# A change to a kernel

A Trainium2 kernel in raw Bass. Each change is traced through the code before it is run; then its result is given, and at the end why.

## The inputs

From the reference program:

~~~python
D_MODEL = 1024
BATCH = 1
SEQ = 512
DEPTH = 4
DEC_BATCH = 8
DEC_SEQ = 1
PAST_LEN = 512
PAGE_SIZE = 128
N_MIXERS = 3
N_RET_LAYERS = (DEPTH + 2) // 3
N_POOL_LAYERS = (DEPTH + 1) // 3
N_DSA_LAYERS = DEPTH // 3
RET_HEADS = 4
RET_KEY_DIM = D_MODEL // RET_HEADS
RET_VAL_DIM = 2 * RET_KEY_DIM
RET_CHUNK = 128
RET_IN = 2 * RET_HEADS * RET_KEY_DIM + 2 * RET_HEADS * RET_VAL_DIM
POOL_WINDOWS = (2, 4, 8, 16)
POOL_GROUP_DIM = D_MODEL // len(POOL_WINDOWS)
POOL_HIST = max(POOL_WINDOWS) - 1
ATTN_HEADS = 8
ATTN_HEAD_DIM = D_MODEL // ATTN_HEADS
IDX_HEADS = 4
IDX_DIM = 64
IDX_SCALE = (IDX_HEADS ** -0.5) * (IDX_DIM ** -0.5)
TOPK_MAX = 256
DSA_Q_BLOCK = 16
DSA_IN = 3 * D_MODEL + IDX_HEADS * IDX_DIM + IDX_DIM + IDX_HEADS
FFN_DIM = -(-8 * D_MODEL // (3 * 256)) * 256
ROPE_THETA = 10000.0
LN_EPS = 1e-5
DEEPNORM_ALPHA = (2.0 * DEPTH) ** 0.25
DEEPNORM_BETA = (8.0 * DEPTH) ** -0.25
kernel_name = "hybrid_retention_pool_dsa_decoder_step"
def setup_inputs(seed: int = 0) -> dict:
    key = jax.random.key(seed)
    ks = jax.random.split(key, 24)
    n_pages = PAST_LEN // PAGE_SIZE
    n_used = DEC_BATCH * n_pages
    n_phys = n_used + (n_used + 3) // 4
    def nrm(k, shape, scale):
        return jax.random.normal(k, shape, F32) * scale
    hv = RET_HEADS * RET_VAL_DIM
    return {
        "x_prompt": nrm(ks[0], (BATCH, SEQ, D_MODEL), 1.0),
        "x_sample": nrm(ks[1], (DEC_BATCH, DEC_SEQ, D_MODEL), 1.0),
        "state_ret": nrm(ks[2], (N_RET_LAYERS, DEC_BATCH, RET_HEADS, RET_KEY_DIM, RET_VAL_DIM), 0.5),
        "state_pool": nrm(ks[3], (N_POOL_LAYERS, DEC_BATCH, POOL_HIST, D_MODEL), 1.0),
        "cache_k": nrm(ks[4], (N_DSA_LAYERS, n_phys, PAGE_SIZE, ATTN_HEADS, ATTN_HEAD_DIM), 1.0),
        "cache_v": nrm(ks[5], (N_DSA_LAYERS, n_phys, PAGE_SIZE, ATTN_HEADS, ATTN_HEAD_DIM), 1.0),
        "cache_kidx": nrm(ks[6], (N_DSA_LAYERS, n_phys, PAGE_SIZE, IDX_DIM), 1.0),
        "page_table": jax.random.permutation(ks[7], n_phys)[:n_used].reshape(DEC_BATCH, n_pages).astype(jnp.int32),
        "ret_w_in": nrm(ks[8], (N_RET_LAYERS, D_MODEL, RET_IN), D_MODEL ** -0.5),
        "ret_norm_g": 1.0 + nrm(ks[9], (N_RET_LAYERS, hv), 0.02),
        "ret_w_out": nrm(ks[10], (N_RET_LAYERS, hv, D_MODEL), hv ** -0.5 * DEEPNORM_BETA),
        "pool_w_grp": nrm(ks[11], (N_POOL_LAYERS, len(POOL_WINDOWS), POOL_GROUP_DIM, POOL_GROUP_DIM),
                          POOL_GROUP_DIM ** -0.5 * DEEPNORM_BETA),
        "pool_scale": 1.0 + nrm(ks[12], (N_POOL_LAYERS, D_MODEL), 0.02),
        "dsa_w_in": nrm(ks[13], (N_DSA_LAYERS, D_MODEL, DSA_IN), D_MODEL ** -0.5),
        "dsa_w_out": nrm(ks[14], (N_DSA_LAYERS, D_MODEL, D_MODEL), D_MODEL ** -0.5 * DEEPNORM_BETA),
        "ffn_w_in": nrm(ks[15], (DEPTH, D_MODEL, 2 * FFN_DIM), D_MODEL ** -0.5),
        "ffn_w_out": nrm(ks[16], (DEPTH, FFN_DIM, D_MODEL), FFN_DIM ** -0.5 * DEEPNORM_BETA),
        "ln_g": 1.0 + nrm(ks[17], (DEPTH, 2, D_MODEL), 0.02),
        "ln_b": nrm(ks[18], (DEPTH, 2, D_MODEL), 0.02),
    }
def setup_inputs(seed=0):
    import zlib
    import numpy as np
    out = dict(_drawn_inputs(seed))
    spreads = {}
    factors = {'ret_norm_g': 8.0, 'pool_scale': 8.0}
    for name, (base, spread) in spreads.items():
        noise = np.random.default_rng([zlib.crc32(name.encode()), seed]).standard_normal(out[name].shape)
        drawn = base * np.exp(spread * noise) if base else spread * noise
        out[name] = __import__('jax').numpy.asarray(drawn.astype(out[name].dtype))
    for name, factor in factors.items():
        out[name] = (out[name] * factor).astype(out[name].dtype)
    return out
~~~

## The kernel

This version passes the check below. Parts that the changes do not touch are left out, as marked.

~~~python
from contextlib import ExitStack
import numpy as np
import concourse.bass as bass
from concourse import mybir
P = 128
D = 1024
DC = D // P
SEQ = 512
NB = 8
T = SEQ + NB
HALF = T // 2
QT = SEQ // P
# ... lines 13 to 15 left out
RH, RK, RV = 4, 256, 512
# ... lines 17 to 19 left out
AH, AD = 8, 128
IH, ID = 4, 64
# ... lines 22 to 30 left out
ASCALE = float(AD) ** -0.5
# ... lines 32 to 38 left out
U32 = mybir.dt.uint32
# ... lines 40 to 60 left out
PER = {
# ... lines 62 to 75 left out
    "kv": dict(d_raw=4, rot=2, d_rope=6, qa_h=2, qa_l=2, k_hi=2, k_lo=2, ks_cp=4, kk_tp=2, vv_tp=2, kn_cp=4, vn_cp=4,
               vv_hi=2, vv_lo=2, kv_out=128, s_mm=8, s_sc=8, nmx=8, p_exp=8, p_rc=8, p_n=8, p_tp=8, p_hi=8, p_lo=8,
               pv=2, o_hi=2, o_lo=2),
# ... lines 79 to 103 left out
class Marks:
# ... lines 105 to 110 left out
        for stage, passes, units in STAGES:
# ... lines 112 to 120 left out
    def here(self, stage, i=0):
        per, first = self.per(stage), self.first[stage]
        def at(name, k):
            name = SHARED.get(name, name)
            return self.sem[name], i * per.get(name, 0) + (first[name] + k)
        return at
# ... lines 127 to 130 left out
    def slot(self, stage, i, k):
# ... lines 132 to 162 left out
SC_AT = [0, 0, 2 * P, 5 * P]
BIAS_AT = [0, P, 3 * P, 6 * P]
# ... lines 165 to 178 left out
def trunk(nc, A, O):
    with ExitStack() as ctx:
        marks = Marks(nc, ctx)
        S = marks.sem
        V, C, G, M = nc.vector, nc.scalar, nc.gpsimd, nc.tensor
# ... lines 184 to 186 left out
        x_h = sb("x_h", [P, DC, T], F32R)
        x_l = sb("x_l", [P, DC, T], F32R)
# ... lines 189 to 202 left out
        ps = ctx.enter_context(nc.psum_tensor("ps", [P, 8, 512], F32))
        def view(buf, start, a, b):
            return buf[:, start:start + a * b].rearrange("p (a b) -> p a b", a=a)
# ... lines 206 to 235 left out
        d_raw, d_f, d_t = view(wf, 0, 2, T), view(wf, 1040, 2, T), wf[:, 2080:2600]
        rl = view(wf, 2600, 2, SEQ)
        kn, vn = view(wf, 2600, QT, P), view(wf, 3112, QT, P)
        pe_ = view(wf, 3624, 2, SEQ)
        dtab, itab = view(wf, 6240, 2, T), view(wf, 7280, 2, T)
        bias, sc = wf[:, 8320:9600], wf[:, 9600:10752]
        rotm, roti, causal = wf[:, 10752:10880], wf[:, 10880:11008], wf[:, 11008:11136]
        kvs = wf[:, 11136:11392].rearrange("p (w d) -> p w d", w=2)
        qs_d, ks_d, vs_d = (wf[:, 11392 + 64 * n:11456 + 64 * n].rearrange("p (h b) -> p h b", h=AH) for n in range(3))
        qi_h, qi_l = view(rr, 8320, 2, T), view(rr, 9360, 2, T)
        ki_h, ki_l = rr[:, 10400:10920], rr[:, 10920:11440]
        q_h, q_l = view(rr, 0, AH, T), view(rr, AH * T, AH, T)
        qa_h, qa_l, ka_h, ka_l = (rr[:, 8320 + n * T:8840 + n * T] for n in range(4))
        va_h, va_l = view(rr, 10400, QT, P), view(rr, 10912, QT, P)
        p_h, p_l = view(rr, 11424, 2, SEQ), view(rr, 12448, 2, SEQ)
        o_h, o_l = q_h, q_l
# ... lines 252 to 255 left out
        dmx, dnm, dsm, drc = (tiny[:, 32 + 4 * n:36 + 4 * n] for n in range(4))
# ... lines 257 to 265 left out
        idx_u, row, part = (wf[0:NB, 4660 + P * n:4660 + P * (n + 1)] for n in range(3))
        far, far_new, rows = wf[0:NB, 5044:5172], wf[0:NB, 5172:5173], wf[:, 5174:5182]
# ... lines 268 to 276 left out
        def halves(ap):
            return ap.rearrange("p (h t) -> p h t", h=2)
# ... lines 279 to 334 left out
        def split_hi(act, stage, i, k):
            n, m = slot_of(stage, i, k), columns(stage, i, k)
            if kind_of(stage) == "ret":
                turn = (marks.unit(stage, i, k) // 4 + 1) * 16
            else:
                turn = (i * (marks.where[stage][1] // 4) + ((marks.unit0[stage] + k) // 4 + 1)) * 16
            act.wait_ge(S[f"w_in{n}"], turn)
            C.activation(whole(stage, k, w_h[:, n % 2, 0:m]), landed(stage, k, n, m), ACT.Copy).then_inc(S["w_hi"], 1)
        def split_lo(dve, stage, i, k):
# ... lines 344 to 348 left out
        def split_next(which, eng, stage, i, k):
            then = marks.next_unit(stage, i, k, 2)
            if then:
                if which is split_hi:
                    eng.wait_ge(*unit_mark("mm", stage, i, k))
                which(eng, *then)
        def multiply(pe, stage, i, k, rhs_h, rhs_l, cs, part=None):
            n = slot_of(stage, i, k)
            part = part or range(cs)
            if part[0] == 0:
                pe.wait_ge(*unit_mark("w_lo", stage, i, k))
            wh = w_h[:, n % 2, :].rearrange("p (c n) -> p c n", n=P)
            wl = w_l[:, n % 2, :].rearrange("p (c n) -> p c n", n=P)
            for c in part:
                for lhs, rhs, term in ((wh, rhs_h, 0), (wh, rhs_l, 1), (wl, rhs_h, 2)):
                    for b, cols in enumerate(prompt_halves()):
                        mm = M.matmul(ps[:, 2 * (n % 2) + b, 0:HALF], lhs[:, c, :], rhs[:, c, cols],
                                      start=(c == 0 and term == 0), stop=(c == cs - 1 and term == 2))
            if part[-1] == cs - 1:
                mm.then_inc(S["mm"], 1)
        def multiply_half(pe, stage, i, k, rhs_h, rhs_l, cs, b):
# ... lines 370 to 373 left out
            cols = prompt_halves()[b]
# ... lines 375 to 405 left out
        def three(out, lhs_h, lhs_l, rhs_h, rhs_l, start=True, stop=True):
            M.matmul(out, lhs_h, rhs_h, start=start, stop=False)
            M.matmul(out, lhs_h, rhs_l, start=False, stop=False)
            return M.matmul(out, lhs_l, rhs_h, start=False, stop=stop)
        def apart(eng):
            eng.wait_ge(S["tiny_c"], 2)
        def carry(eng):
            eng.sem_inc(S["carried"], 1)
# ... lines 414 to 456 left out
        def _(pool):
# ... lines 458 to 460 left out
            def ret(stage):
# ... lines 462 to 464 left out
                def head(ap, i, b=None):
# ... lines 466 to 548 left out
            def kv_out(stage, n):
                past = marks.here("past" + stage[2:])
                for i in range(n):
                    at = marks.here(stage, i)
                    for q in range(2):
# ... lines 554 to 557 left out
                        for w, (name, src, few) in enumerate((("kn_cp", kn, 6), ("vn_cp", vn, 7))):
                            pool.wait_ge(*at(name, 2 * q + 2))
                            cols = bass.ds(i * (2 * AD) + q * AD, AD)
# ... lines 561 to 613 left out
        def _(act):
# ... lines 615 to 625 left out
            def ret(stage):
# ... lines 627 to 630 left out
                def before_gates(i):
# ... lines 632 to 637 left out
                    def raw_qk(n):
                        if i:
                            act.wait_ge(*marks.here(stage, i - 1)("ot", n + 1))
                        C.activation(halves(raw[:, n]), acc[slot_of(stage, i, n) % 2], ACT.Copy,
                                     scale=1.0 if n < 2 else RK ** -0.5).then_inc(S["raw_qk"], 1)
# ... lines 643 to 650 left out
                    def kn_hi(t):
                        act.wait_ge(*at("kt", t // 2 + 1))
                        C.activation(kn_h[:, t], ps[:, 4 + t // 2, (t % 2) * RK:(t % 2 + 1) * RK], ACT.Copy,
                                     scale=hc(i, t, t + 1)).then_inc(S["kn_hi"], 1)
# ... lines 655 to 669 left out
                    def gate_hi(i, t):
                        act.wait_ge(*marks.here(stage, i)("gate_m", t + 1))
                        cols = slice(t * P, (t + 1) * P) if t < QT else slice(SEQ, T)
# ... lines 673 to 779 left out
            def d_copy(at, k, stage, i, unit, slot):
                act.wait_ge(*unit_mark("mm", stage, i, unit))
                C.activation(halves(d_raw[:, slot]), acc[unit % 2], ACT.Copy).then_inc(S["d_raw"], 1)
# ... lines 783 to 803 left out
            def queries(stage):
                at = marks.here(stage)
                def point(n):
# ... lines 807 to 812 left out
                    elif n == 3:
                        act.wait_ge(*at("ki_w", 1))
                        C.activation(wcol, ps[0:32, 6, 301:302], ACT.Copy, scale=float(D)).then_inc(S["wcol"], 1)
                        C.activation(rel[:, PAST:PAST + 1], ps[0:32, 6, 300:301], ACT.Relu, scale=float(D)
# ... lines 817 to 823 left out
                        C.activation(rel[:, 0:PAST], ps[0:32, 6, :], ACT.Relu).then_inc(S["rel"], 1)
                    elif n == 15:
                        act.wait_ge(*at("sc_mm", 1))
                        C.activation(scs[:, 0:PAST], ps[0:NB, 7, :], ACT.Copy).then_inc(S["sc_cp"], 1)
                        C.activation(scs[:, PAST:PAST + 1], ps[0:NB, 6, 0:1], ACT.Copy).then_inc(S["sc_cp"], 1)
                for k in range(8):
                    act.wait_ge(*at("d_rope", 3 * (k - 2) + 3))
                    d_copy(at, k, stage, 0, k, k % 2)
                    split_next(split_hi, act, stage, 0, k)
                    point(2 * k)
                    act.wait_ge(*at("d_rope", 3 * k + 3))
# ... lines 835 to 875 stand in the diff
                C.activation(sm[:, 0:TOPK], ps[0:64, 4, 0:TOPK], ACT.Copy).then_inc(S["b64"], 1)
                C.activation(sm[:, TOPK:TOPK + 1], ps[0:64, 7, 303:304], ACT.Copy).then_inc(S["b64"], 1)
                act.wait_ge(*at("smx", 2))
                C.activation(sm, sm, ACT.Exp, bias=smc[:, 1:2], scale=ASCALE, accum_out=smc[:, 2:3]).then_inc(S["sm_e"], 1)
                act.wait_ge(*at("osum", 2))
                C.activation(o_h[:, :, SEQ:T], osum.rearrange("p b h -> p h b"), ACT.Copy).then_inc(S["o_hi"], 1)
            def p_hi(at, m, t):
                w = (t + 1) * P
                act.wait_ge(*at("p_tp", m + 1))
                C.activation(p_h[:, t % 2, 0:w], ps[:, 4 + t, 0:w], ACT.Copy).then_inc(S["p_hi"], 1)
            def up(stage, n):
                for i in passes(act, n):
                    at = marks.here(stage, i)
                    for q in range(2):
                        act.wait_ge(*unit_mark("mm", stage, i, 2 * q))
                        C.activation(halves(sil[:, q]), acc[0], ACT.Silu).then_inc(S["sil"], 1)
                        split_next(split_hi, act, stage, i, 2 * q)
                        split_next(split_hi, act, stage, i, 2 * q + 1)
# ... lines 894 to 904 left out
            def norm(stage, which):
# ... lines 906 to 908 left out
                for c in range(DC):
                    act.wait_ge(*at("ln_e", c + 1))
                    col = which * DC + c
                    def affine(to):
                        return C.activation(to[:, c, :], ln_e[:, c], ACT.Identity, scale=lncol[:, 0, col:col + 1],
                                            bias=lncol[:, 1, col:col + 1])
# ... lines 915 to 955 left out
        def _(dve):
# ... lines 957 to 986 left out
            def ret(stage):
# ... lines 988 to 990 left out
                def before_gates(i):
# ... lines 992 to 1014 left out
                    def v_lo(n):
                        dve.wait_ge(*at("v_hi", n + 1))
                        if n < VC:
                            cols = slice(n * P, (n + 1) * P)
# ... lines 1019 to 1057 left out
                    def gate(i, t):
# ... lines 1059 to 1061 left out
                        cols, n = (slice(t * P, (t + 1) * P), P) if t < QT else (slice(SEQ, T), NB)
                        V.tensor_tensor(sg[:, :, cols], view(ps[:, OT_BANK[t]], 0, VC, n), sg[:, :, cols], ALU.mult
                                        ).then_inc(S["gate_m"], 1)
                    def gate_lo(i, t):
                        dve.wait_ge(*marks.here(stage, i)("gate_hi", t + 1))
                        cols = slice(t * P, (t + 1) * P) if t < QT else slice(SEQ, T)
# ... lines 1068 to 1190 left out
            def pooling(stage):
# ... lines 1192 to 1210 left out
                for g, w in enumerate(WINDOWS):
# ... lines 1212 to 1214 left out
                    for l in range(g + 1):
                        to, sh, n = win[l % 2], 2 ** l, done[0]
# ... lines 1217 to 1224 left out
                    win_op(n, lambda: V.scalar_tensor_tensor(dd[:, :, 16:SEQ], last[:, :, 16:SEQ], 1.0 / w,
                                                             xs[:, :, 16:SEQ], ALU.mult, ALU.subtract))
                    win_op(0, lambda: V.tensor_tensor(dd[:, :, 0:16], last[:, :, 0:16], table, ALU.mult))
                    dve.wait_ge(*at("pl_hist", 2))
                    past = ps[:, 6 + g // 2, (g % 2) * 240:(g % 2) * 240 + 240].rearrange("p (c b t) -> p c b t", c=2, b=NB)
                    for c in range(2):
                        win_op(0, lambda: V.tensor_reduce(dd[:, c, SEQ:T], past[:, c, :, HIST - w + 1:HIST], AX.X, ALU.add))
                    n = done[0]
                    win_op(n, lambda: V.tensor_tensor(dd[:, :, 0:16], dd[:, :, 0:16], xs[:, :, 0:16], ALU.subtract))
                    win_op(0, lambda: V.tensor_tensor(dd[:, :, SEQ:T], dd[:, :, SEQ:T], xd, ALU.add))
                    n = done[0]
                    win_op(n, lambda: V.scalar_tensor_tensor(dd[:, :, SEQ:T], dd[:, :, SEQ:T], 1.0 / w, xd, ALU.mult,
                                                             ALU.subtract))
                    assert done[0] == POOL_OPS[g], done
                    dve.wait_ge(*at("d_hi", g + 1))
                    V.tensor_tensor(d_l[:, 2 * g:2 * g + 2], dd, d_h[:, 2 * g:2 * g + 2].bitcast(F32), ALU.subtract
                                    ).then_inc(S["d_lo"], 1)
# ... lines 1242 to 1251 stand in the diff
            def index(stage):
                at = marks.here(stage)
                dve.wait_ge(*at("tab_in", 80))
                for k in range(4):
                    split_next(split_lo, dve, stage, 0, k)
                    if k < 3:
                        d_rotate(at, k, itab, k % 2, k % 2)
                        dve.wait_ge(*at("d_rope", 3 * k + 3))
                        keep = qi_d[:, k] if k < 2 else ki_d
                        V.tensor_copy(keep, d_f[:, k % 2, SEQ:T]).then_inc(S["sv_i"], 1)
                        dve.wait_ge(*at("d_hi", k + 1))
                        hi, lo = (qi_h[:, k, :], qi_l[:, k, :]) if k < 2 else (ki_h, ki_l)
                        V.tensor_tensor(lo, d_f[:, k % 2], hi.bitcast(F32), ALU.subtract).then_inc(S["d_lo"], 1)
                dve.wait_ge(*at("ki_cp", 4))
                for n in range(12):
                    t, h = n // 4 + 1, n % 4
                    w, to, ev = (t + 1) * P, SC_AT[t], (t - 1) * 5 + h
# ... lines 1269 to 1272 left out
                    else:
                        dve.wait_ge(*at("sc", ev))
                        V.scalar_tensor_tensor(sc[:, to:to + w], rl[:, n % 2, 0:w], wi[:, t, h:h + 1], sc[:, to:to + w],
                                               ALU.mult, ALU.add).then_inc(S["sc"], 1)
# ... lines 1277 to 1280 left out
            def queries(stage):
# ... lines 1282 to 1314 left out
                for k in range(8):
# ... lines 1316 to 1321 left out
                    V.tensor_tensor(q_l[:, k], d_f[:, k % 2], q_h[:, k].bitcast(F32), ALU.subtract).then_inc(S["q_lo"], 1)
                    for r in range(6):
                        pick(6 * k + r)
                V.tensor_copy(bias[:, 0:P], causal).then_inc(S["bias"], 1)
                dve.wait_ge(*at("pick", 96))
                for t in range(1, QT):
                    w = (t + 1) * P
                    V.tensor_scalar(bias[:, BIAS_AT[t]:BIAS_AT[t] + w], sc[:, SC_AT[t]:SC_AT[t] + w], 0.5 * GONE, -BIG,
                                    ALU.is_gt, ALU.mult).then_inc(S["bias"], 1)
                dve.wait_ge(*at("bias", 4))
            def attend(stage, n):
                dve.wait_ge(*marks.here(stage)("kv_out", 0))
                late = marks.here("past" + stage[2:])
                dve.wait_ge(*late("sc_cp", 0))
                def select(op):
                    r = op // 3
                    if op % 3 == 0:
                        if r:
                            dve.wait_ge(*late("sp_pick", op))
                        V.max(mx8[0:NB], scs).then_inc(S["sp_pick"], 1)
                    elif op % 3 == 1:
                        dve.wait_ge(*late("sp_pick", op))
                        V.max_index(idx_u[:, 8 * r:8 * r + 8].bitcast(U32), mx8[0:NB], scs).then_inc(S["sp_pick"], 1)
                    else:
                        dve.wait_ge(*late("sp_pick", op))
                        V.match_replace(scs, mx8[0:NB], scs, GONE).then_inc(S["sp_pick"], 1)
                def find_rows():
                    dve.wait_ge(*late("sp_pick", 3 * ROUNDS))
                    V.tensor_copy(part, idx_u.bitcast(U32)).then_inc(S["row"], 1)
                    V.tensor_scalar(far_new, scs[:, PAST:PAST + 1], 0.5 * GONE, -BIG, ALU.is_gt, ALU.mult
                                    ).then_inc(S["row"], 1)
                    dve.wait_ge(*late("row", 1))
                    V.tensor_scalar(far, part, float(PAST), -BIG, ALU.is_ge, ALU.mult).then_inc(S["row"], 1)
                    V.tensor_scalar(row, part, float(PAST - 1), base[:, 0:1], ALU.min, ALU.add).then_inc(S["row"], 1)
                    for j in range(1, PAGES):
                        dve.wait_ge(*late("row", 2 * j + 2))
                        V.tensor_scalar(idx_u, part, float(j * P), base[:, j:j + 1], ALU.is_ge, ALU.mult
# ... lines 1359 to 1412 stand in the diff
                                ks_d.rearrange("p h b -> p b h"), ALU.mult).then_inc(S["pr"], 1)
                V.memset(pz, 0.0).then_inc(S["pz"], 1)
                for b in range(NB):
                    dve.wait_ge(*at(f"kp_in{b}", 16))
                    dve.wait_ge(*at("qc", b + 1))
                    keys = picked[b].rearrange("p (a n) -> p a n", a=2)
                    V.tensor_tensor(keys, keys, ps[:, 2 * (b % 2):2 * (b % 2) + 2, :], ALU.mult).then_inc(S["kmm"], 1)
                    dve.wait_ge(*at("kmm", b + 1))
                    V.tensor_reduce(sp_[:, b * AH:(b + 1) * AH], picked[b].rearrange("p (h d) -> p h d", h=AH), AX.X, ALU.add
                                    ).then_inc(S["kr_v"], 1)
                dve.wait_ge(*at("s64", 1))
                dve.wait_ge(*at("b64", 2))
                V.tensor_tensor(sm[:, 0:TOPK], ps[0:64, 6, 0:TOPK], sm[:, 0:TOPK], ALU.add).then_inc(S["sm"], 1)
                V.scalar_tensor_tensor(sm[:, TOPK:TOPK + 1], ps[0:64, 7, 0:1], float(D), sm[:, TOPK:TOPK + 1],
                                       ALU.mult, ALU.add).then_inc(S["sm"], 1)
# ... lines 1428 to 1430 left out
                V.tensor_scalar(smc[:, 1:2], smc[:, 0:1], -ASCALE, None, ALU.mult).then_inc(S["smx"], 1)
                dve.wait_ge(*at("sm_e", 1))
                V.reciprocal(smc[:, 3:4], smc[:, 2:3]).then_inc(S["sm_n"], 1)
                dve.wait_ge(*at("sm_n", 1))
                V.tensor_scalar(sm, sm, smc[:, 3:4], None, ALU.mult).then_inc(S["sm_n"], 1)
                dve.wait_ge(*at("sm_n", 2))
                V.tensor_scalar(dg, ident[0:64, 0:64], sm[:, TOPK:TOPK + 1], None, ALU.mult).then_inc(S["dg"], 1)
# ... lines 1438 to 1441 left out
                V.scalar_tensor_tensor(osum, view(ps[:, 7], 64, NB, AH), float(D), vs_d.rearrange("p h b -> p b h"),
                                       ALU.mult, ALU.mult).then_inc(S["osum"], 1)
# ... lines 1444 to 1456 left out
            def p_lo(at, m, t):
                w = (t + 1) * P
                dve.wait_ge(*at("p_hi", m + 1))
                V.tensor_tensor(p_l[:, t % 2, 0:w], ps[:, 4 + t, 0:w], p_h[:, t % 2, 0:w].bitcast(F32), ALU.subtract
                                ).then_inc(S["p_lo"], 1)
# ... lines 1462 to 1546 left out
        def _(pe):
            def turn(out, src, n):
                return M.transpose(out, src, ident[0:n, 0:n])
# ... lines 1550 to 1559 left out
            def ret(stage):
# ... lines 1561 to 1587 left out
                for i in range(RH):
# ... lines 1589 to 1625 left out
                    def turn_outputs(i, t, free):
# ... lines 1627 to 1630 left out
                        for c in range(VC):
                            if t < QT:
                                mm = turn(ps[:, OT_BANK[t], c * P:(c + 1) * P], normed(t)[:, c * P:(c + 1) * P], P)
                            else:
                                rows = ident[0:36, 0:64].rearrange("p (j g) -> p g j", j=2)[:, 0:NB // 2]
                                mm = M.matmul(ps[:, OT_BANK[t], c * NB:(c + 1) * NB], normed(t)[0:36, c * P:(c + 1) * P],
                                              rows, start=True, stop=True)
# ... lines 1638 to 1736 left out
            def pooling(stage):
# ... lines 1738 to 1745 left out
                for c in range(DC):
                    mm = turn(ps[:, 6 + c // 4, (c % 4) * n:(c % 4 + 1) * n], hist[0:n, c * P:(c + 1) * P], n)
                    if c % 4 == 3:
                        mm.then_inc(S["pl_hist"], 1)
                for g in range(4):
                    pe.wait_ge(*unit_mark("w_lo", stage, 0, g))
                    pe.wait_ge(*at("d_lo", g + 1))
                    pe.wait_ge(*(at("y_sc", 2 * g) if g else at("z_add", 0)))
                    slot = slot_of(stage, 0, g) % 2
                    wh, wl = (w[:, slot, 0:512].rearrange("p (c n) -> p c n", c=2) for w in (w_h, w_l))
                    for m in range(2):
                        for b, cols in enumerate(prompt_halves()):
                            for c in range(2):
                                to = slice(m * P, (m + 1) * P)
# ... lines 1760 to 1768 stand in the diff
                pe.wait_ge(*at("z_add", 0))
                multiply_first(pe, stage, x_h, x_l)
                pe.wait_ge(*at("tab_in", 80))
                for k in range(4):
                    if k >= 2:
                        pe.wait_ge(*at("d_raw", k - 1))
                        multiply(pe, stage, 0, k, x_h, x_l, DC)
                    if k < 3:
                        pe.wait_ge(*at("d_raw", k + 1))
                        if k:
                            pe.wait_ge(*at("d_rope", 3 * k))
                        rotate(at, k, roti, k % 2)
                pe.wait_ge(*at("d_rope", 9))
                pe.wait_ge(*at("d_raw", 4))
                for t in range(QT):
                    turn(ps[:, 6, t * P:(t + 1) * P], d_raw[:, 1, t * P:(t + 1) * P], P)
                    turn(ps[:, 7, P + t * ID:P + (t + 1) * ID], d_f[0:ID, 0, t * P:(t + 1) * P], ID)
                turn(ps[0:NB, 7, 0:P], d_raw[:, 1, SEQ:T], P)
                turn(ps[0:NB, 7, 384:448], d_f[0:ID, 0, SEQ:T], ID).then_inc(S["wi_tp"], 1)
                pe.wait_ge(*at("d_lo", 3))
                for n in range(12):
                    t, h = n // 4 + 1, n % 4
                    rows, tile = slice(ID * (h % 2), ID * (h % 2) + ID), slice(t * P, (t + 1) * P)
                    w = (t + 1) * P
                    pe.wait_ge(*(at("rl", n - 3) if n >= 4 else at("ki_cp", 4)))
                    three(ps[:, 4 + n % 4, 0:w], qi_h[rows, h // 2, tile], qi_l[rows, h // 2, tile], ki_h[rows, 0:w],
                          ki_l[rows, 0:w]).then_inc(S["s_idx"], 1)
            def queries(stage):
                at = marks.here(stage)
                def point(n):
# ... lines 1799 to 1829 left out
                    elif n == 15:
                        pe.wait_ge(*at("rel", 2))
                        pe.wait_ge(*at("lw", 1))
                        M.matmul(ps[0:NB, 7, :], lw, rel[:, 0:PAST], start=True, stop=True)
                        M.matmul(ps[0:NB, 6, 0:1], lw, rel[:, PAST:PAST + 1], start=True, stop=True
                                 ).then_inc(S["sc_mm"], 1)
                pe.wait_ge(*at("rl", 0))
                for k in range(8):
                    pe.wait_ge(*at("d_raw", k - 1))
                    multiply(pe, stage, 0, k, x_h, x_l, DC)
                    point(2 * k)
                    pe.wait_ge(*at("d_raw", k + 1))
                    pe.wait_ge(*at("d_rope", 3 * k))
                    rotate(at, k, rotm, k % 2)
                    point(2 * k + 1)
            def attend(stage, n):
                pieces = [(0, range(0, 4)), (0, range(4, 8)), (1, range(0, 2)), (1, range(2, 4))]
                pe.wait_ge(*marks.here(stage)("d_raw", 0))
# ... lines 1848 to 1898 stand in the diff
                    mm = three(ps[:, 4, t * P:(t + 1) * P], va_h[:, j], va_l[:, j], p_h[:, t % 2, j * P:(j + 1) * P],
                               p_l[:, t % 2, j * P:(j + 1) * P], j == 0, j == t)
                return mm
            def past(stage):
                at = marks.here(stage)
                def spread_q(b):
                    if b >= 2:
                        pe.wait_ge(*at("kmm", b - 1))
                    for h in range(AH):
                        mm = M.matmul(ps[:, 2 * (b % 2) + h // 4, (h % 4) * AD:(h % 4 + 1) * AD],
                                      qs_d[:, h, b:b + 1].to_broadcast([P, P]), ident[:], start=True, stop=True)
# ... lines 1910 to 1912 left out
                pe.wait_ge(*at("o_lo", 0))
                M.matmul(ps[0:64, 4, 0:TOPK], expand, far, start=True, stop=True)
                pe.wait_ge(*at("pr", 1))
                M.matmul(ps[0:64, 7, 0:1], prod, avg[:, 0:1], start=True, stop=True)
                M.matmul(ps[0:64, 7, 303:304], expand, far_new, start=True, stop=True).then_inc(S["b64_mm"], 1)
# ... lines 1918 to 1920 left out
                turn(ps[0:64, 6, 0:TOPK], sp_, P).then_inc(S["s64"], 1)
                pe.wait_ge(*at("dg", 1))
                turn(ps[:, 6, 0:64], sm[:, 0:TOPK], 64)
                M.matmul(ps[:, 7, 64:128], avg[0:64, :], dg, start=True, stop=True).then_inc(S["pt_t"], 1)
# ... lines 1925 to 2077 left out
~~~

## The check

Each version is built for the chip and then run in the instruction-level simulator with its race detector on. The run must end, and the outputs must be finite and agree with the reference within bounds. A version can fail by a data race, a semaphore race, a deadlock, NaN or inf, wrong values, a read of memory that it has not written, or a refusal by the build. The simulator fills memory that was never written with NaN and refuses most reads of bytes that still belong to an earlier tile.

## Change 1, to the kernel above

~~~diff
--- before.py
+++ after.py
@@ -835,41 +835,48 @@
                     C.activation(q_h[:, k, :], d_f[:, k % 2], ACT.Copy).then_inc(S["q_hi"], 1)
                     point(2 * k + 1)
             def attend(stage, n):
-                for i in range(n):
+                def key_row(g):
+                    at, q = marks.here(stage, g // 2), g % 2
+                    act.wait_ge(*at("d_rope", 3 * q))
+                    d_copy(at, 0, stage, g // 2, 2 * q, 0)
+                    split_next(split_hi, act, stage, g // 2, 2 * q)
+                def query(g):
+                    at, q = marks.here(stage, g // 2), g % 2
+                    act.wait_ge(*at("s_mm", 4 * q))
+                    C.activation(qa_h.rearrange("p (o t) -> p o t", o=1), q_h[:, g:g + 1, :], ACT.Copy).then_inc(S["qa_h"], 1)
+                key_row(0)
+                query(0)
+                for g in range(2 * n):
+                    i, q = g // 2, g % 2
                     at = marks.here(stage, i)
-                    for q in range(2):
-                        head = bass.ds(i * 2 + q, 1) if not isinstance(i, int) else slice(2 * i + q, 2 * i + q + 1)
-                        act.wait_ge(*at("d_rope", 3 * q))
-                        d_copy(at, 0, stage, i, 2 * q, 0)
-                        split_next(split_hi, act, stage, i, 2 * q)
-                        apart(act)
-                        act.wait_ge(*at("pv", q))
-                        C.activation(qa_h.rearrange("p (o t) -> p o t", o=1), q_h[:, head, :], ACT.Copy
-                                     ).then_inc(S["qa_h"], 1)
-                        act.wait_ge(*at("vv_tp", q))
-                        d_copy(at, 1, stage, i, 2 * q + 1, 1)
-                        split_next(split_hi, act, stage, i, 2 * q + 1)
-                        act.wait_ge(*at("d_rope", 3 * q + 3))
-                        C.activation(ka_h, d_f[:, 0], ACT.Copy).then_inc(S["k_hi"], 1)
-                        act.wait_ge(*at("kv_out", 64 * q))
-                        act.wait_ge(*at("kk_tp", q + 1))
-                        C.activation(kn, view(ps[:, 6], 0, QT, P), ACT.Copy).then_inc(S["kn_cp"], 1)
-                        C.activation(kvs[0:NB, 0], ps[0:NB, 4, 0:P], ACT.Copy).then_inc(S["kn_cp"], 1)
-                        act.wait_ge(*at("vv_tp", q + 1))
-                        C.activation(va_h, view(ps[:, 7], 0, QT, P), ACT.Copy).then_inc(S["vv_hi"], 1)
-                        C.activation(vn, view(ps[:, 7], 0, QT, P), ACT.Copy).then_inc(S["vn_cp"], 1)
-                        C.activation(kvs[0:NB, 1], ps[0:NB, 5, 0:P], ACT.Copy).then_inc(S["vn_cp"], 1)
-                        for t in range(QT):
-                            w, m = (t + 1) * P, 4 * q + t
-                            act.wait_ge(*at("nmx", m + 1))
-                            C.activation(pe_[:, t % 2, 0:w], pe_[:, t % 2, 0:w], ACT.Exp, bias=dnm[:, t:t + 1],
-                                         accum_out=dsm[:, t:t + 1]).then_inc(S["p_exp"], 1)
-                            if t:
-                                p_hi(at, m - 1, t - 1)
-                        p_hi(at, 4 * q + 3, 3)
-                        apart(act)
-                        act.wait_ge(*at("pv", q + 1))
-                        C.activation(o_h[:, head, 0:SEQ], ps[:, 4:5, :], ACT.Copy).then_inc(S["o_hi"], 1)
+                    act.wait_ge(*at("d_rope", 3 * q + 3))
+                    act.wait_ge(*at("s_mm", 4 * q))
+                    C.activation(ka_h, d_f[:, 0], ACT.Copy).then_inc(S["k_hi"], 1)
+                    act.wait_ge(*at("vv_tp", q))
+                    d_copy(at, 1, stage, i, 2 * q + 1, 1)
+                    split_next(split_hi, act, stage, i, 2 * q + 1)
+                    act.wait_ge(*at("kv_out", 64 * q))
+                    act.wait_ge(*at("kk_tp", q + 1))
+                    C.activation(kvs[0:NB, 0], ps[0:NB, 4, 0:P], ACT.Copy).then_inc(S["kn_cp"], 1)
+                    C.activation(kn, view(ps[:, 6], 0, QT, P), ACT.Copy).then_inc(S["kn_cp"], 1)
+                    act.wait_ge(*at("vv_tp", q + 1))
+                    C.activation(kvs[0:NB, 1], ps[0:NB, 5, 0:P], ACT.Copy).then_inc(S["vn_cp"], 1)
+                    C.activation(va_h, view(ps[:, 7], 0, QT, P), ACT.Copy).then_inc(S["vv_hi"], 1)
+                    C.activation(vn, view(ps[:, 7], 0, QT, P), ACT.Copy).then_inc(S["vn_cp"], 1)
+                    for t in range(QT):
+                        w, m = (t + 1) * P, 4 * q + t
+                        act.wait_ge(*at("nmx", m + 1))
+                        C.activation(pe_[:, t % 2, 0:w], pe_[:, t % 2, 0:w], ACT.Exp, bias=dnm[:, t:t + 1],
+                                     accum_out=dsm[:, t:t + 1]).then_inc(S["p_exp"], 1)
+                        if t:
+                            p_hi(at, m - 1, t - 1)
+                        if g < 2 * n - 1 and t == 2:
+                            key_row(g + 1)
+                    p_hi(at, 4 * q + 3, 3)
+                    if g < 2 * n - 1:
+                        query(g + 1)
+                    act.wait_ge(*at("pv", q + 1))
+                    C.activation(o_h[:, g:g + 1, 0:SEQ], ps[:, 4:5, :], ACT.Copy).then_inc(S["o_hi"], 1)
             def past(stage):
                 at = marks.here(stage)
                 act.wait_ge(*at("b64_mm", 1))
@@ -1242,10 +1249,10 @@
                     if g:
                         residual(g - 1)
                 residual(3)
-            def d_rotate(at, k, tab, slot, to):
+            def d_rotate(at, k, tab, slot, to, bank=4):
                 dve.wait_ge(*at("rot", k + 1))
                 dve.wait_ge(*at("d_rope", 3 * k))
-                V.tensor_tensor(halves(d_t), ps[:, 4:6, 0:HALF], halves(tab[:, 1]), ALU.mult).then_inc(S["d_rope"], 1)
+                V.tensor_tensor(halves(d_t), ps[:, bank:bank + 2, 0:HALF], halves(tab[:, 1]), ALU.mult).then_inc(S["d_rope"], 1)
                 V.tensor_tensor(d_f[:, to], d_raw[:, slot], tab[:, 0], ALU.mult).then_inc(S["d_rope"], 1)
                 dve.wait_ge(*at("d_rope", 3 * k + 2))
                 V.tensor_tensor(d_f[:, to], d_f[:, to], d_t, ALU.add).then_inc(S["d_rope"], 1)
@@ -1359,54 +1366,67 @@
                                         ).then_inc(S["row"], 1)
                         dve.wait_ge(*late("row", 2 * j + 3))
                         V.tensor_tensor(row, row, idx_u, ALU.add).then_inc(S["row"], 1)
-                for i in range(n):
+                def key_row(g):
+                    at, q = marks.here(stage, g // 2), g % 2
+                    dve.wait_ge(*at("k_hi", q))
+                    dve.wait_ge(*at("kk_tp", q))
+                    d_rotate(at, q, dtab, 0, 0, 5)
+                def query(g):
+                    at, q = marks.here(stage, g // 2), g % 2
+                    dve.wait_ge(*at("qa_h", q + 1))
+                    dve.wait_ge(*at("s_mm", 4 * q))
+                    V.tensor_copy(qa_l.rearrange("p (o t) -> p o t", o=1), q_l[:, g:g + 1, :].bitcast(F32)
+                                  ).then_inc(S["qa_l"], 1)
+                split_next(split_lo, dve, stage, 0, 0)
+                query(0)
+                key_row(0)
+                for g in range(2 * n):
+                    i, q = g // 2, g % 2
                     at = marks.here(stage, i)
-                    for q in range(2):
-                        head = slice(2 * i + q, 2 * i + q + 1)
-                        split_next(split_lo, dve, stage, i, 2 * q)
-                        dve.wait_ge(*at("qa_h", q + 1))
-                        V.tensor_copy(qa_l.rearrange("p (o t) -> p o t", o=1), q_l[:, head, :].bitcast(F32)
-                                      ).then_inc(S["qa_l"], 1)
-                        d_rotate(at, q, dtab, 0, 0)
-                        dve.wait_ge(*at("d_rope", 3 * q + 3))
-                        V.tensor_copy(ks_d[:, head], d_f[:, 0:1, SEQ:T]).then_inc(S["ks_cp"], 1)
-                        dve.wait_ge(*at("k_hi", q + 1))
-                        V.tensor_tensor(ka_l, d_f[:, 0], ka_h.bitcast(F32), ALU.subtract).then_inc(S["k_lo"], 1)
-                        split_next(split_lo, dve, stage, i, 2 * q + 1)
-                        dve.wait_ge(*at("d_raw", 2 * q + 2))
-                        V.tensor_copy(vs_d[:, head], d_raw[:, 1:2, SEQ:T]).then_inc(S["ks_cp"], 1)
-                        dve.wait_ge(*at("vn_cp", 2 * q + 2))
-                        V.tensor_tensor(va_l, view(ps[:, 7], 0, QT, P), va_h.bitcast(F32), ALU.subtract
-                                        ).then_inc(S["vv_lo"], 1)
-                        if 2 * i + q == 6:
-                            find_rows()
-                            dve.wait_ge(*late("row_t", 1))
-                            V.tensor_copy(rows.bitcast(U32), ps[:, 7, 0:NB]).then_inc(S["row_c"], 1)
-                        for t in range(QT):
-                            w, m, to = (t + 1) * P, 4 * q + t, BIAS_AT[t]
-                            dve.wait_ge(*at("s_mm", m + 1))
-                            if t >= 2:
-                                dve.wait_ge(*at("p_tp", m - 1))
-                            carry(dve)
-                            V.tensor_tensor_reduce(out=pe_[:, t % 2, 0:w], in0=ps[:, 4 + t, 0:w], in1=bias[:, to:to + w],
-                                                   scale=ASCALE, scalar=-3.0e38, op0=ALU.add, op1=ALU.max,
-                                                   accum_out=dmx[:, t:t + 1]).then_inc(S["s_sc"], 1)
-                            dve.wait_ge(*at("s_sc", m + 1))
-                            V.tensor_scalar(dnm[:, t:t + 1], dmx[:, t:t + 1], -1.0, None, ALU.mult).then_inc(S["nmx"], 1)
-                            if 2 * i + q < 6:
-                                select(2 * (4 * (2 * i + q) + t))
-                                select(2 * (4 * (2 * i + q) + t) + 1)
-                            dve.wait_ge(*at("p_exp", m + 1))
-                            V.reciprocal(drc[:, t:t + 1], dsm[:, t:t + 1]).then_inc(S["p_rc"], 1)
-                            dve.wait_ge(*at("p_rc", m + 1))
-                            V.tensor_scalar(pe_[:, t % 2, 0:w], pe_[:, t % 2, 0:w], drc[:, t:t + 1], None, ALU.mult
-                                            ).then_inc(S["p_n"], 1)
-                            if t:
-                                p_lo(at, m - 1, t - 1)
-                        p_lo(at, 4 * q + 3, 3)
-                        dve.wait_ge(*at("o_hi", q + 1))
-                        V.tensor_tensor(o_l[:, head, 0:SEQ], ps[:, 4:5, :], o_h[:, head, 0:SEQ].bitcast(F32), ALU.subtract
-                                        ).then_inc(S["o_lo"], 1)
+                    dve.wait_ge(*at("d_rope", 3 * q + 3))
+                    V.tensor_copy(ks_d[:, g:g + 1], d_f[:, 0:1, SEQ:T]).then_inc(S["ks_cp"], 1)
+                    dve.wait_ge(*at("k_hi", q + 1))
+                    V.tensor_tensor(ka_l, d_f[:, 0], ka_h.bitcast(F32), ALU.subtract).then_inc(S["k_lo"], 1)
+                    split_next(split_lo, dve, stage, i, 2 * q + 1)
+                    dve.wait_ge(*at("d_raw", 2 * q + 2))
+                    V.tensor_copy(vs_d[:, g:g + 1], d_raw[:, 1:2, SEQ:T]).then_inc(S["ks_cp"], 1)
+                    dve.wait_ge(*at("vn_cp", 2 * q + 2))
+                    V.tensor_tensor(va_l, view(ps[:, 7], 0, QT, P), va_h.bitcast(F32), ALU.subtract
+                                    ).then_inc(S["vv_lo"], 1)
+                    if g == 6:
+                        find_rows()
+                        dve.wait_ge(*late("row_t", 1))
+                        V.tensor_copy(rows.bitcast(U32), ps[:, 7, 0:NB]).then_inc(S["row_c"], 1)
+                    for t in range(QT):
+                        w, m, to = (t + 1) * P, 4 * q + t, BIAS_AT[t]
+                        dve.wait_ge(*at("s_mm", m + 1))
+                        if t >= 2:
+                            dve.wait_ge(*at("p_tp", m - 1))
+                        carry(dve)
+                        V.tensor_tensor_reduce(out=pe_[:, t % 2, 0:w], in0=ps[:, 4 + t, 0:w], in1=bias[:, to:to + w],
+                                               scale=ASCALE, scalar=-3.0e38, op0=ALU.add, op1=ALU.max,
+                                               accum_out=dmx[:, t:t + 1]).then_inc(S["s_sc"], 1)
+                        dve.wait_ge(*at("s_sc", m + 1))
+                        V.tensor_scalar(dnm[:, t:t + 1], dmx[:, t:t + 1], -1.0, None, ALU.mult).then_inc(S["nmx"], 1)
+                        if g < 6:
+                            select(2 * (4 * g + t))
+                            select(2 * (4 * g + t) + 1)
+                        dve.wait_ge(*at("p_exp", m + 1))
+                        V.reciprocal(drc[:, t:t + 1], dsm[:, t:t + 1]).then_inc(S["p_rc"], 1)
+                        dve.wait_ge(*at("p_rc", m + 1))
+                        V.tensor_scalar(pe_[:, t % 2, 0:w], pe_[:, t % 2, 0:w], drc[:, t:t + 1], None, ALU.mult
+                                        ).then_inc(S["p_n"], 1)
+                        if t:
+                            p_lo(at, m - 1, t - 1)
+                    if g < 2 * n - 1:
+                        split_next(split_lo, dve, stage, (g + 1) // 2, 2 * ((g + 1) % 2))
+                    p_lo(at, 4 * q + 3, 3)
+                    if g < 2 * n - 1:
+                        key_row(g + 1)
+                        query(g + 1)
+                    dve.wait_ge(*at("o_hi", q + 1))
+                    V.tensor_tensor(o_l[:, g:g + 1, 0:SEQ], ps[:, 4:5, :], o_h[:, g:g + 1, 0:SEQ].bitcast(F32), ALU.subtract
+                                    ).then_inc(S["o_lo"], 1)
             def past(stage):
                 at = marks.here(stage)
                 V.tensor_tensor(prod.rearrange("p (b h) -> p b h", b=NB), qs_d.rearrange("p h b -> p b h"),
@@ -1760,9 +1780,9 @@
                                 mm = three(ps[:, 2 * m + b, 0:HALF], wh[:, c, to], wl[:, c, to],
                                            d_h[:, 2 * g + c, cols], d_l[:, 2 * g + c, cols], c == 0, c == 1)
                     mm.then_inc(S["mm"], 1)
-            def rotate(at, k, m, slot):
+            def rotate(at, k, m, slot, bank=4):
                 for b, cols in enumerate(prompt_halves()):
-                    mm = M.matmul(ps[:, 4 + b, 0:HALF], m, d_raw[:, slot, cols], start=True, stop=True)
+                    mm = M.matmul(ps[:, bank + b, 0:HALF], m, d_raw[:, slot, cols], start=True, stop=True)
                 mm.then_inc(S["rot"], 1)
             def index(stage):
                 at = marks.here(stage)
@@ -1848,51 +1868,58 @@
                 for k, part in pieces:
                     multiply(pe, stage, 0, k, x_h, x_l, DC, part)
                 late = marks.here("past" + stage[2:])
-                for i in range(n):
+                def key_row(g):
+                    at, q = marks.here(stage, g // 2), g % 2
+                    pe.wait_ge(*at("d_raw", 2 * q + 1))
+                    rotate(at, q, rotm, 0, 5)
+                pe.wait_ge(*late("sc_cp", 0))
+                key_row(0)
+                for g in range(2 * n):
+                    i, q = g // 2, g % 2
                     at = marks.here(stage, i)
-                    for q in range(2):
-                        pe.wait_ge(*at("d_raw", 2 * q + 1))
-                        pe.wait_ge(*at("o_lo", q))
-                        rotate(at, q, rotm, 0)
-                        multiply(pe, stage, i, 2 * q + 1, x_h, x_l, DC, range(4, 8))
-                        pe.wait_ge(*at("d_rope", 3 * q + 3))
-                        pe.wait_ge(*at("p_lo", 4 * q))
-                        for t in range(QT):
-                            turn(ps[:, 6, t * P:(t + 1) * P], d_f[:, 0, t * P:(t + 1) * P], P)
-                        turn(ps[0:NB, 4, 0:P], d_f[:, 0, SEQ:T], P).then_inc(S["kk_tp"], 1)
-                        pe.wait_ge(*at("d_raw", 2 * q + 2))
-                        for t in range(QT):
-                            turn(ps[:, 7, t * P:(t + 1) * P], d_raw[:, 1, t * P:(t + 1) * P], P)
-                        turn(ps[0:NB, 5, 0:P], d_raw[:, 1, SEQ:T], P).then_inc(S["vv_tp"], 1)
-                        pe.wait_ge(*at("qa_l", q + 1))
-                        pe.wait_ge(*at("k_lo", q + 1))
-                        for t in range(QT):
-                            w, tile = (t + 1) * P, slice(t * P, (t + 1) * P)
-                            if t == 0:
-                                pe.wait_ge(*at("kn_cp", 2 * q + 2))
-                            elif t == 1:
-                                pe.wait_ge(*at("vn_cp", 2 * q + 2))
-                            elif t == 3:
-                                pe.wait_ge(*at("vv_lo", q + 1))
-                                if 2 * i + q == 6:
-                                    pe.wait_ge(*late("row", 10))
-                                    turn(ps[:, 7, 0:NB], row, NB).then_inc(S["row_t"], 1)
-                                    pe.wait_ge(*late("row_c", 1))
-                            three(ps[:, 4 + t, 0:w], qa_h[:, tile], qa_l[:, tile], ka_h[:, 0:w], ka_l[:, 0:w]
-                                  ).then_inc(S["s_mm"], 1)
-                        for t in range(QT):
-                            m = 4 * q + t
-                            if q == 0:
-                                multiply(pe, stage, i, 2 + pieces[t][0], x_h, x_l, DC, pieces[t][1])
-                            elif i < n - 1:
-                                multiply(pe, stage, i + 1, pieces[t][0], x_h, x_l, DC, pieces[t][1])
-                            pe.wait_ge(*at("p_n", m + 1))
-                            for j in range(t + 1):
-                                mm = turn(ps[:, 4 + t, j * P:(j + 1) * P], pe_[:, t % 2, j * P:(j + 1) * P], P)
-                            mm.then_inc(S["p_tp"], 1)
-                            if t:
-                                output(at, m - 1, t - 1)
-                        output(at, 4 * q + 3, 3).then_inc(S["pv"], 1)
+                    multiply(pe, stage, i, 2 * q + 1, x_h, x_l, DC, range(4, 8))
+                    pe.wait_ge(*at("d_rope", 3 * q + 3))
+                    for t in range(QT):
+                        turn(ps[:, 6, t * P:(t + 1) * P], d_f[:, 0, t * P:(t + 1) * P], P)
+                    pe.wait_ge(*at("o_lo", q))
+                    turn(ps[0:NB, 4, 0:P], d_f[:, 0, SEQ:T], P).then_inc(S["kk_tp"], 1)
+                    pe.wait_ge(*at("d_raw", 2 * q + 2))
+                    pe.wait_ge(*at("p_lo", 4 * q))
+                    for t in range(QT):
+                        turn(ps[:, 7, t * P:(t + 1) * P], d_raw[:, 1, t * P:(t + 1) * P], P)
+                    turn(ps[0:NB, 5, 0:P], d_raw[:, 1, SEQ:T], P).then_inc(S["vv_tp"], 1)
+                    pe.wait_ge(*at("qa_l", q + 1))
+                    pe.wait_ge(*at("k_lo", q + 1))
+                    for t in range(QT):
+                        w, tile = (t + 1) * P, slice(t * P, (t + 1) * P)
+                        if t == 0:
+                            pe.wait_ge(*at("kn_cp", 2 * q + 1))
+                        elif t == 1:
+                            pe.wait_ge(*at("vn_cp", 2 * q + 1))
+                        elif t == 2:
+                            pe.wait_ge(*at("kn_cp", 2 * q + 2))
+                        elif t == 3:
+                            pe.wait_ge(*at("vv_lo", q + 1))
+                            if g == 6:
+                                pe.wait_ge(*late("row", 10))
+                                turn(ps[:, 7, 0:NB], row, NB).then_inc(S["row_t"], 1)
+                                pe.wait_ge(*late("row_c", 1))
+                        three(ps[:, 4 + t, 0:w], qa_h[:, tile], qa_l[:, tile], ka_h[:, 0:w], ka_l[:, 0:w]
+                              ).then_inc(S["s_mm"], 1)
+                    for t in range(QT):
+                        m = 4 * q + t
+                        if g < 2 * n - 1:
+                            multiply(pe, stage, (g + 1) // 2, 2 * ((g + 1) % 2) + pieces[t][0], x_h, x_l, DC, pieces[t][1])
+                        pe.wait_ge(*at("p_n", m + 1))
+                        for j in range(t + 1):
+                            mm = turn(ps[:, 4 + t, j * P:(j + 1) * P], pe_[:, t % 2, j * P:(j + 1) * P], P)
+                        mm.then_inc(S["p_tp"], 1)
+                        if t == 3 and g < 2 * n - 1:
+                            pe.wait_ge(*at("p_lo", m))
+                            key_row(g + 1)
+                        if t:
+                            output(at, m - 1, t - 1)
+                    output(at, 4 * q + 3, 3).then_inc(S["pv"], 1)
             def output(at, m, t):
                 pe.wait_ge(*at("p_lo", m + 1))
                 for j in range(t + 1):
~~~

### Trace

1. The diff in order.
 - ACT `attend`: loops are flattened to `g`. `key_row(g)` (d_raw slot 0 copy plus `split_hi`) and `query(g)` (`qa_h`) are hoisted. `ka_h` gains a `s_mm` wait. The `kvs` copies move ahead of `kn` and of `va_h`/`vn`. `apart` is gone.
 - DVE `d_rotate`: `bank` parameter, default 4.
 - DVE `attend`: `key_row` (bank 5 rotation, `d_f[:,0]`) and `query` (`qa_l`) run at the end of the previous g. `split_lo` moves after the t loop.
 - PE `rotate`: `bank` parameter. PE `attend`: `key_row(g+1)` runs inside t==3, a `sc_cp` wait leads, `o_lo` and `p_lo` waits move later, and t==0/1/2 wait on new `kn_cp`/`vn_cp` values.

2. Operand check. `ps[:, 5:7, 0:HALF]` with HALF=260 stays inside the 8 banks, one bank per matmul. `ps[:, bank + b, 0:HALF]` is 260 fp32 columns, under 512. Other callers keep bank 4. No new buffer exists, so no space sum is due.

3. g=0 prologue. Could rotation 0 hit bank 5 or 6 while another engine reads it? Bank 5 last held the k=7 rotation of `queries`, read by DVE. PE waits `d_raw` 1, and ACT made that copy after `d_rope` base 0, which counts all of `queries`' ropes. Bank 6 was read by ACT in `scs[:, PAST:PAST + 1]`, the second `sc_cp`. PE has `pe.wait_ge(*late("sc_cp", 0))`, the same mark DVE uses before it reads `scs`. The definition of first marks is left out. Its use by DVE as "scs complete" fits a base following `queries`. Some `queries` points are unprinted; DVE's last `d_rope` comes near the end of its own queue there. This closes as far as printed.

4. g=0, DVE: `split_next(...0,0)`, `query(0)` waits `qa_h` 1, then `key_row(0)` waits `k_hi` 0, `kk_tp` 0, `rot` 1. ACT's last read of `d_f[:,0]`, for `q_h[6]`, lies ahead of `qa_h` on ACT's strict FIFO, and the completed `qa_h` mark is waited on. `d_rope` 0 is met by `queries`. PE's `rot` needs `d_raw` 1, behind the first multiplies and the `sc_cp` wait. No cycle.

5. Middle trip: g=2 (i=1,q=0) to g=3 (q=1). PE at t=3 (m=3): multiplies the tail piece, waits `p_n` 4, turns P into bank 7, then waits `p_lo` 3 and `d_raw` 3. `p_lo` 3 means the DVE reads of banks 4, 5, 6 (t=0,1,2) are complete, and each followed ACT's `p_hi` read. Rotation into banks 5 and 6 is therefore free of readers. Do the `output` matmuls collide? They write bank 4 on PE itself. DVE then reads 5:7 after `rot` 2 while PE writes bank 4: different banks. ACT reads bank 7 in `p_hi(3)`. Clean.

6. Deadlock question at that spot. PE waits `d_raw` 3, produced by ACT `key_row(3)` after exp(2) and `p_hi(1)`. It needs mm of unit 2 of pass 1, which PE issues at t=0,1 with pieces (0,0:4),(0,4:8). That is earlier than PE's `p_n` 2 wait, so it is available. `split_hi` then waits `w_in` and the same mm. `w_in`'s issuer lines are partly left out; the unit order 2g+2, 2g+3, 2g+4 is unchanged. `p_lo` 3 comes from DVE at t=3 after `p_n` 4. It needs `p_hi` 3, which ACT issues after exp(3), needing `nmx` 4, which DVE has given. DVE `p_lo(3)` needs `p_hi` 4, from `p_tp` 4, which PE raises before its `key_row`. DVE `key_row(3)` needs `rot`. ACT `query(3)` needs only `s_mm`. All lead forward.

7. Weights. DVE's `split_lo` of unit 2(g+1)+2 now follows the t loop; does PE need it sooner? PE during g multiplies units 2(g+1) and 2(g+1)+1. Unit 2(g+1) was split at the end of g-1 (or by the prologue call for g=0), and unit 2g+3 by `split_next(..., 2 * q + 1)` before the t loop. PE needs 2(g+1)+2 only in g+1. Slot reuse: ACT waits mm of the old unit before `w_h` is rewritten, and `w_lo` of that unit preceded its mm. At g=7 the next-g splits are skipped; g=6 already issued unit 14's successor, and 15's comes mid-trip. The sequence is complete.

8. `d_raw[:,0]` reuse. ACT overwrites after `d_rope` 3q' of the next trip, i.e. all three ropes of g, whose first rope waited for `rot`, so PE's read is over too. Accumulator banks 0,1 are rewritten by unit 2(g+1) only after PE saw `d_raw` 2q+1. Banks 2,3 follow `d_raw` 2q+2, waited before the v turns.

9. `d_raw[:,1]`: the ACT copy waits `vv_tp` q for PE. DVE's `vs_d` read of the previous trip needs another order. ACT's previous trip waited `pv`, which needs `p_lo`, later on DVE than `vs_d`. Ordered.

10. `d_f[:,0]`: `key_row(g+1)` on DVE waits `k_hi` g+1 in total (ACT read) and `kk_tp` g+1 (PE reads, including the SEQ:T turn, which is the incrementing one). DVE's own `ks_d` and `ka_l` reads lie many instructions back on its FIFO and are completed before `s_mm` (PE waited `k_lo`).

11. `qa_h`/`qa_l`: both wait `s_mm` 4(g+1), the last reader of trip g. `q_h[:, g+1]` is not the head `o_h[:, g]` being written, so the alias is harmless. `ka_h` waits `s_mm` 4q, meaning g-1's reads ended; `ka_l` follows DVE's same wait in `query(g)`.

12. PSUM banks early in a trip. PE turns keys into bank 6 after `d_rope` 3q+3, so the rotation has been read. Bank 4 follows `o_lo` q, DVE's read of the old output (ACT's read preceded it). Bank 7 follows `p_lo` 4q, the t=3 read. Bank 5 was freed by the rope.

13. Reordered copies. `kn_cp` 2q+1 is now `kvs` from bank 4, and PE t=0 writes bank 4 after it: correct. `vn_cp` 2q+1 is `kvs` from bank 5, guarding t=1. `kn_cp` 2q+2 is bank 6, guarding t=2. `vv_lo` for bank 7 follows `vn_cp` 2q+2, hence both `va_h` and `vn`. Pool waits 2q+2 for each name, so both copies are done whichever is first. `va_h` and `va_l` rewriting follows `pv` and `o_hi` of the prior trip.

14. Removed `apart`: it waits `tiny_c` at 2, an early constant mark, and orders none of the accesses above. Its reason in the builder is not printed; with static slices no data order rests on it. `carry` stays.

15. Weighing: no certain fault was met. The riskiest new access is the rotation of g+1 into banks 5 and 6 in the midst of the P transposes, closed by `pe.wait_ge(*at("p_lo", m))`. Next is rotation 0 in bank 6, closed by `late("sc_cp", 0)`. Residual doubt lies in unprinted `queries` points and in `apart`. The forecast is a pass.

Verdict before the run: it passes the check (chance of passing: 83 in 100).

### Result

The version passed the check. It also gave the right result on a Trainium2 chip.

## Why change 1 passed

A near version failed with a data race:

~~~text
PsumBankConflict: PSUM bank conflict (core 0): Activation READ(ps) and the earlier PE WRITE(ps) both use PSUM bank 5, partitions 0-31, and nothing orders them: the earlier instruction is PE instruction #11168 and engine Activation is only synchronized with PE instructions through #11163.
Prior Instruction I-20101 :  PE Matmult out=[dt.float32@ps_set+2560:[[4096, 8], [1, 128]]] in=[dt.float32@ident_set:[[128, 128], [1, 128]], dt.float32@wf_set+1032:[[11924, 128], [1, 8]]] start_tensor_calc=True stop_tensor_calc=True is_transpose=True tile_size=(128, 32) tile_position=(0, 0)  update:S[vv_tp]++1
[cut]
~~~

From that version to this one:

~~~diff
--- before.py
+++ after.py
@@ -858,5 +858,5 @@
                     act.wait_ge(*at("kv_out", 64 * q))
                     act.wait_ge(*at("kk_tp", q + 1))
-                    C.activation(kvs[0:NB, 0], ps[0:NB, 5, P:2 * P], ACT.Copy).then_inc(S["kn_cp"], 1)
+                    C.activation(kvs[0:NB, 0], ps[0:NB, 4, 0:P], ACT.Copy).then_inc(S["kn_cp"], 1)
                     C.activation(kn, view(ps[:, 6], 0, QT, P), ACT.Copy).then_inc(S["kn_cp"], 1)
                     act.wait_ge(*at("vv_tp", q + 1))
@@ -1882,5 +1882,6 @@
                     for t in range(QT):
                         turn(ps[:, 6, t * P:(t + 1) * P], d_f[:, 0, t * P:(t + 1) * P], P)
-                    turn(ps[0:NB, 5, P:2 * P], d_f[:, 0, SEQ:T], P).then_inc(S["kk_tp"], 1)
+                    pe.wait_ge(*at("o_lo", q))
+                    turn(ps[0:NB, 4, 0:P], d_f[:, 0, SEQ:T], P).then_inc(S["kk_tp"], 1)
                     pe.wait_ge(*at("d_raw", 2 * q + 2))
                     pe.wait_ge(*at("p_lo", 4 * q))
@@ -1893,7 +1894,6 @@
                         w, tile = (t + 1) * P, slice(t * P, (t + 1) * P)
                         if t == 0:
-                            pe.wait_ge(*at("o_lo", q))
+                            pe.wait_ge(*at("kn_cp", 2 * q + 1))
                         elif t == 1:
-                            pe.wait_ge(*at("kn_cp", 2 * q + 1))
                             pe.wait_ge(*at("vn_cp", 2 * q + 1))
                         elif t == 2:
~~~

The tight place is the two small turns at the start of a head. PE writes the sample key into `ps[0:NB, 4, 0:P]` and the sample value into `ps[0:NB, 5, 0:P]`, while ACT may still be copying the first into `kvs`. Nothing makes the value turns wait for that copy, so only separate banks keep them apart.

In the near version the key went to `ps[0:NB, 5, P:2 * P]`. ACT read it after `kk_tp`, while PE's later turn, the one that increments `vv_tp`, wrote the same bank. The message shows that write at offset 2560 = 5 × 512, bank 5, and says ACT is synchronized with PE only through #11163. The ACT access is the first `kvs` copy: it is the only ACT read of bank 5 between the `kk_tp` wait and the `vv_tp` wait, and the later `kvs` copy from bank 5 waits for `vv_tp`. Disjoint columns do not help: the Trainium skill's PSUM page states the collision by bank and 32-partition quadrant.

Bank 4 brings its own hazards, and both close. `pe.wait_ge(*at("o_lo", q))` holds the turn until the previous head's output has been read from bank 4, and `kn_cp` at `2 * q + 1` holds the first score matmul until `kvs` is copied. `vn_cp` at `2 * q + 1` does this for bank 5. The early rotation into banks 5 and 6 is held by `pe.wait_ge(*at("p_lo", m))`.

The trace in hindsight. Steps 12 and 13 decided it: they close bank 4 with `o_lo` q before the turn and `kn_cp` 2q+1 before the first score, and bank 5 with `vn_cp` 2q+1. They do not say outright that moving the key turn out of bank 5 keeps ACT's `kvs` read off the value turn, though the banks they list imply it. Step 5 closes the early rotation, with `p_lo` 3 recounted as the reads for t=0, 1, 2.



Step 3 leans on the unprinted first marks and `queries` points, step 6 on the partly unprinted `w_in` issue, step 7 on the partly unprinted split code, and step 14 on the unprinted role of `tiny_c`. The pass settles these doubts for the simulator; the chip run gave the right result.

To carry over. When PSUM scratch regions are moved in a pipelined kernel, list by bank and quadrant, not by columns, each read on another engine and the next PE write to that bank. Then find a wait that covers that read (on its own count, or on one raised only after the read has completed), or a different bank or quadrant.
